# A change to a kernel

A Trainium2 kernel in raw Bass. Each change is traced through the code before it is run; then its result is given, and at the end why.

## The inputs

From the reference program:

~~~python
D_MODEL = 1024
BATCH = 1
SEQ = 128
DEPTH = 2
DEC_BATCH = 1
DEC_SEQ = 1024
PAST_LEN = 128
GRID_W = 64
N_EVEN = (DEPTH + 1) // 2
N_ODD = DEPTH // 2
EPS = 1e-6
RET_HEADS = 4
RET_DK = 128
RET_DV = 128
RET_CHUNK = 128
ROPE_BASE = 10000.0
GMLP_GROUPS = 4
GMLP_CH = 128
GMLP_CHUNK = 128
AB_SPLITS = (RET_HEADS * RET_DK, RET_HEADS * RET_DK, RET_HEADS * RET_DV, RET_HEADS * RET_DV, GMLP_GROUPS * GMLP_CH, GMLP_GROUPS * GMLP_CH)
AB_IN = sum(AB_SPLITS)
AB_OUT = RET_HEADS * RET_DV + GMLP_GROUPS * GMLP_CH
D_RNN = D_MODEL
LRU_BLOCKS = 8
LRU_BS = D_RNN // LRU_BLOCKS
LRU_C = 8.0
CONV_W = 4
CONV_PAD_L = 2
CONV_PAD_R = 1
D_FF = 4 * D_MODEL
kernel_name = 'hybrid_retention_gmlp_rglru_dit_step'
~~~

The reference program's inputs, by name, type and shape:

~~~text
x_prompt: float32 [1, 128, 1024]
x_sample: float32 [1, 1024, 1024]
c: float32 [1, 1024]
c_ctx: float32 [1024]
state_ret_fwd: float32 [1, 1, 4, 128, 128]
state_ret_bwd: float32 [1, 1, 4, 128, 128]
state_lru_fwd: float32 [1, 1, 1024]
state_lru_bwd: float32 [1, 1, 1024]
mod_w: float32 [2, 1024, 6144]
mod_b: float32 [2, 6144]
norm_mix: float32 [2, 1024]
norm_mlp: float32 [2, 1024]
mlp_w1: float32 [2, 1024, 4096]
mlp_w2: float32 [2, 4096, 1024]
ab_w_in: float32 [1, 1024, 3072]
ab_w_out: float32 [1, 1024, 1024]
ret_decay_fwd: float32 [1, 4]
ret_decay_bwd: float32 [1, 4]
gmlp_ws: float32 [1, 4, 128, 128]
gmlp_bs: float32 [1, 4, 128]
lru_w_in: float32 [1, 1024, 2048]
lru_conv_w: float32 [1, 4, 1024]
lru_conv_b: float32 [1, 1024]
lru_gate_a_w: float32 [1, 2, 8, 128, 128]
lru_gate_a_b: float32 [1, 2, 1024]
lru_gate_x_w: float32 [1, 2, 8, 128, 128]
lru_gate_x_b: float32 [1, 2, 1024]
lru_lambda: float32 [1, 2, 1024]
lru_w_out: float32 [1, 1024, 1024]
final_norm: float32 [1024]
~~~

## The kernel

This version passes the check below. Parts that the changes do not touch are left out, as marked.

~~~python
from contextlib import ExitStack
import numpy as np
import concourse.bass as bass
from concourse import mybir
F32 = mybir.dt.float32
F32R = mybir.dt.float32r
ALU = mybir.AluOpType
ACT = mybir.ActivationFunctionType
ds = bass.ds
P = 128
D_MODEL = 1024
LAT = 1024
CTX = 128
TOK = LAT + CTX
BANKS = 3
CH = TOK // BANKS
NCH = TOK // P
LCH = LAT // P
KT = D_MODEL // P
# ... lines 20 to 38 left out
BLK_UNITS, BLK_ITEMS, BLK_MINIS = 2, 6, 4
# ... lines 40 to 42 left out
class Place:
    def __init__(self, units, items, minis):
        self.units, self.items, self.minis = units, items, minis
    def after(self, units, items, minis):
        return Place(self.units + units, self.items + items, self.minis + minis)
AT_MIX = [Place(0, START_ITEMS, START_ITEMS), None]
AT_OUT = [AT_MIX[0].after(HEADS * HEAD_UNITS, HEADS * HEAD_ITEMS, HEADS * HEAD_MINIS), None]
AT_MLP = [AT_OUT[0].after(KT, KT, 0), None]
AT_MIX[1] = AT_MLP[0].after(GROUPS * GRP_UNITS, GROUPS * GRP_ITEMS, GROUPS * GRP_MINIS)
AT_OUT[1] = AT_MIX[1].after(KT * BLK_UNITS, KT * BLK_ITEMS, KT * BLK_MINIS)
AT_MLP[1] = AT_OUT[1].after(KT, KT, 0)
AT_END = AT_MLP[1].after(GROUPS * GRP_UNITS, GROUPS * GRP_ITEMS, GROUPS * GRP_MINIS)
UNITS = AT_END.units
H_NORM = (0, 2 * KT, 3 * KT, 5 * KT)
H_MIX = (KT, 4 * KT)
MIX_ORDER = ((0, 1, 2, 4, 5, 6, 3, 7), tuple(range(KT)))
LATE = (2, 1)
class Steps:
    def __init__(self):
        self.base, self.n, self.loop, self.per = 0, 0, None, 0
    def enter(self, loop, per):
        self.base, self.n, self.loop, self.per = self.base + self.n, 0, loop, per
# ... lines 65 to 67 left out
    def done(self):
        self.n += 1
        return self.base + self.n if self.loop is None else self.loop * self.per + (self.base + self.n)
def build(nc, a):
    with ExitStack() as ctx:
# ... lines 73 to 78 left out
        def sb(name, shape, at=None, dtype=F32):
            size = 4 * int(np.prod(shape))
            return nc.alloc_sbuf_tensor_at(name, [P] + list(shape), dtype, offset=region(size) if at is None else at)
# ... lines 82 to 84 left out
        mix = sb("mix", [KT, TOK], x_at)
# ... lines 86 to 125 left out
        rate = [tile_at(1, "rate_f"), tile_at(3, "rate_b")]
        gated = [tile_at(2, "gated_f"), tile_at(4, "gated_b")]
        gelu_gate = tile_at(5, "gelu_gate")
        work = [tile_at(6, "work_f"), tile_at(7, "work_b")]
# ... lines 130 to 171 left out
        x_spill = nc.dram_tensor("x_spill", (P, KT * TOK), F32, kind="Internal").ap()
        def sem(name):
            return ctx.enter_context(nc.semaphore(name))
# ... lines 175 to 177 left out
        unit_done = sem("unit_done")
# ... lines 179 to 196 left out
        sq_added = sem("sq_added")
        gained_ready = sem("gained_ready")
        ssq_done = sem("ssq_done")
        ssq_read = sem("ssq_read")
        rstd_ready = sem("rstd_ready")
        scaled = sem("scaled")
        relu_ready = sem("relu_ready")
        activated = sem("activated")
        part_hi = sem("part_hi")
        h_ready = sem("h_ready")
        x_spilled = sem("x_spilled")
        x_back = [sem("x_back_first"), sem("x_back_rest")]
        projected = sem("projected")
        k_ready = sem("k_ready")
        q_ready = sem("q_ready")
        o_var = sem("o_var")
        o_root = sem("o_root")
        o_ready = sem("o_ready")
        vf_root = sem("vf_root")
        vf_ready = sem("vf_ready")
        gm_out = sem("gm_out")
        state_in = sem("state_in")
        state_out = sem("state_out")
        relu2_ready = sem("relu2_ready")
        hid_part_hi = sem("hid_part_hi")
        hid_ready = sem("hid_ready")
# ... lines 223 to 229 stand in the diff
        gate_landed = sem("gate_landed")
        tanh_ready = sem("tanh_ready")
        root_ready = sem("root_ready")
        lru_done = sem("lru_done")
        stored = sem("stored")
        passed = sem("passed")
        powers_used = sem("powers_used")
        act_exp = sem("act_exp")
        under_root = sem("under_root")
        act_step = sem("act_step")
        dve_step = sem("dve_step")
        def by_bank(t):
            return t.rearrange("p (c t) -> p c t", c=BANKS)
        def whole(s):
            return psum[:, s, :, 0:CH]
        def part(s, n):
            return psum[:, s, n // 3, n % 3 * P:(n % 3 + 1) * P]
        def chunk(t, n):
            return t[:, n * P:(n + 1) * P]
        def tile_of(t, k):
            return t[:, k, :] if isinstance(k, int) else t[:, ds(k, 1), :].rearrange("p a t -> p (a t)")
        def col(t, n):
            return t[:, n:n + 1] if isinstance(n, int) else t[:, ds(n, 1)]
        def at(i, per, c):
            return c if i is None else i * per + c
        def tokens(t):
# ... lines 256 to 264 left out
        def item_out(eng, i, per, c):
            eng.wait_ge(read_out[c % 2], at(i, per // 2, c // 2 + 2))
# ... lines 267 to 293 left out
        def _(sp):
            sp.nop().then_inc(state_out, 32)
# ... lines 296 to 312 left out
            def out_proj(l, w, mods=()):
                for c in range(KT):
# ... lines 315 to 318 left out
                    if c == 1:
                        sp.wait_ge(h_ready, H_MIX[l] + 3)
                        sp.dma_start(x[:, 0:3, :].rearrange("p k t -> p (k t)"), x_spill[:, 0:3 * TOK]).then_inc(x_back[0], 16)
                    if c == 2:
                        sp.wait_ge(h_ready, H_MIX[l] + KT)
                        sp.dma_start(x[:, 3:KT, :].rearrange("p k t -> p (k t)"), x_spill[:, 3 * TOK:]).then_inc(x_back[1], 16)
            def mlp(l):
                u = AT_MLP[l].units
                with sp.Fori(0, GROUPS) as g:
# ... lines 328 to 342 left out
            def head(h):
                for j, section in enumerate(SECTIONS):
                    load_unit(h, HEAD_UNITS, j, cols(a["ab_w_in"][0], h * P + section * HD))
                    if j == 2:
                        sp.wait_ge(unit_done, h * HEAD_UNITS + 1)
# ... lines 348 to 352 left out
                item_out(sp, h, HEAD_ITEMS, AT_MIX[0].items + 6)
                sp.dma_start(a["new_ret_bwd"][0, 0, ds(h, 1)].rearrange("a d e -> (a d) e"), chunk(s_bwd, LCH)).then_inc(state_out, 16)
                item_out(sp, h, HEAD_ITEMS, AT_MIX[0].items + 8)
                sp.dma_start(a["new_ret_fwd"][0, 0, ds(h, 1)].rearrange("a d e -> (a d) e"), chunk(k_bwd, LCH)).then_inc(state_out, 16)
            head(0)
            with sp.Fori(1, HEADS) as h:
# ... lines 359 to 361 left out
            with sp.Fori(0, KT) as b:
                load_unit(b, BLK_UNITS, AT_MIX[1].units, cols(a["lru_w_in"][0], b * P + D_MODEL))
                load_unit(b, BLK_UNITS, AT_MIX[1].units + 1, cols(a["lru_w_in"][0], b * P))
# ... lines 365 to 371 left out
            sp.wait_ge(lru_done, 1 + KT)
            sp.dma_start(a["new_lru_fwd"][0, 0].rearrange("(b p) -> p b", p=P), lru_last[:, 0, :]).then_inc(stored, 16)
            sp.dma_start(a["new_lru_bwd"][0, 0].rearrange("(b p) -> p b", p=P), lru_last[:, 1, :]).then_inc(stored, 16)
            for n in range(NCH):
                item_out(sp, None, 0, AT_END.items + n)
                dst = a["y_sample"][0, n * P:(n + 1) * P, :] if n < LCH else a["y_prompt"][0]
                sp.dma_start(dst, y_rows[:, n, :]).then_inc(stored, 16)
            sp.wait_ge(stored, 16 * (NCH + 2))
            sp.wait_ge(state_out, 32 + 32 * HEADS)
            sp.wait_ge(x_spilled, 32)
        @block.gpsimd
        def _(pool):
            pool.nop().then_inc(split_done, 2)
            pool.memset(ones[:], 1.0).then_inc(ones_set, 1)
            pool.memset(eps[:], EPS).then_inc(ones_set, 1)
            def split(i, s):
                pool.wait_ge(raw_landed[s], at(i, 16, 16))
                if i is not None:
                    pool.wait_ge(unit_done, i * 2 + (s - 1))
                pool.sem_inc(passed, 1)
                pool.tensor_copy(w_hi[:, s, :], w_raw[:, s, :]).then_inc(hi_done, 1)
                pool.wait_ge(hi_done, at(i, 2, s + 1))
                pool.tensor_tensor(w_lo[:, s, :], w_raw[:, s, :], w_hi[:, s, :].bitcast(F32), ALU.subtract).then_inc(split_done, 1)
            def low_part(k):
                pool.wait_ge(part_hi, H_MIX[1] + k + 1)
                pool.tensor_tensor(h_lo[:, k, 0:TOK], mix[:, k, :], h_hi[:, k, 0:TOK].bitcast(F32), ALU.subtract).then_inc(h_ready, 1)
            def block_products(b, last):
                pool.wait_ge(xc_ready, b + 2)
                for d in range(2):
                    item_out(pool, b, BLK_ITEMS, AT_MIX[1].items + 3 + 2 * d)
                    pool.tensor_tensor(gated[d][:], gated[d][:], xc[:], ALU.mult).then_inc(gated_ready, 1)
# ... lines 403 to 418 stand in the diff
                block_products(b, False)
            split(first + KT - 1, 0)
            split(first + KT - 1, 1)
            block_products(KT - 1, True)
            with pool.Fori(first + KT, UNITS // 2) as i:
                split(i, 0)
                split(i, 1)
        @block.tensor
        def _(pe):
            pe.nop().then_inc(read_out[0], 1)
            pe.nop().then_inc(read_out[1], 1)
            def take_set(i, per, c):
                pe.wait_ge(read_out[c % 2], at(i, per // 2, c // 2 + 1))
                return c % 2
            def three_passes(s, tiles, hi, lo, in_hi, in_lo, width=TOK, first=True, last=True, before=None, behind=None):
                for n, k in enumerate(tiles):
                    if before:
                        before(n)
                    for w, v in ((hi[k], in_hi), (hi[k], in_lo), (lo[k], in_hi)):
                        for c in range(BANKS):
                            end = width if c == BANKS - 1 else (c + 1) * CH
                            mm = pe.matmul(psum[:, s, c, 0:end - c * CH], w, v[:, k, c * CH:end],
                                           start=(first and n == 0 and w is hi[k] and v is in_hi),
                                           stop=(last and n == len(tiles) - 1 and w is lo[k]))
                    if behind:
                        behind(n)
                return mm
# ... lines 446 to 464 left out
            def norm_waits(n):
                def before(k):
                    pe.wait_ge(h_ready, H_NORM[n] + k + 1)
# ... lines 468 to 504 left out
            I0, U0 = AT_MIX[0].items, AT_MIX[0].units
            M0 = FIRST_MODS
            def head(h):
                def big(item, unit):
                    waits = norm_waits(0) if isinstance(h, int) and unit == 0 else (None, None)
                    return project(h, HEAD_ITEMS, I0 + item, HEAD_UNITS, U0 + unit, *waits)
                def mini(item):
                    return take_set(h, HEAD_ITEMS, I0 + item)
# ... lines 513 to 516 left out
                big(0, 0).then_inc(unit_done, 1)
                big(1, 1).then_inc(unit_done, 1)
# ... lines 519 to 522 left out
                big(3, 2).then_inc(unit_done, 1)
# ... lines 524 to 528 left out
                big(5, 3).then_inc(unit_done, 1)
# ... lines 530 to 543 left out
                big(9, 4).then_inc(unit_done, 1)
# ... lines 545 to 549 left out
                item_out(pe, h, HEAD_ITEMS, I0 + 8)
# ... lines 551 to 561 left out
                big(13, 5).then_inc(unit_done, 1)
# ... lines 563 to 568 left out
                for n in range(NCH):
                    last = pe.matmul(part(s, n), chunk(kT, n), tile_of(wsT, h), start=True, stop=True)
                last.then_inc(mini_done, 1)
                mod_col(7)
            def out_proj(l):
# ... lines 574 to 576 left out
                for tiles, early in spans:
                    for c in range(2):
# ... lines 579 to 581 left out
                        def tile_ready(n):
                            if c == 0:
                                pe.wait_ge(h_ready, H_MIX[l] + n + (1 if early else KT - late + 1))
                        mm = three_passes((I + c) % 2, tiles, parts(w_hi, U + c, KT), parts(w_lo, U + c, KT), h_hi, h_lo,
                                          first=early, last=not early, before=tile_ready)
                        if not early:
                            mm.then_inc(unit_done, 1)
                for c in range(2, KT):
                    project(None, 0, I + c, 0, U + c, width=TOK).then_inc(unit_done, 1)
            def mlp(l):
                I, U = AT_MLP[l].items, AT_MLP[l].units
                def group(g):
# ... lines 594 to 598 left out
                    for j in range(GRP):
                        waits = norm_waits(2 * l + 1) if isinstance(g, int) and g == 0 and j == 0 else (None, None)
                        project(g, GRP_ITEMS, I + j, GRP_UNITS, U + j, *waits).then_inc(unit_done, 1)
# ... lines 602 to 614 left out
                    for half in range(2):
                        second(U + GRP, half, (GRP - 1,), first=False).then_inc(unit_done if half else mini_done, 1)
                    mod_col(3)
                    for j in range(1, GRP):
                        unit = U + GRP + j
                        for half in range(2):
# ... lines 621 to 623 left out
                            second(unit, half, range(GRP)).then_inc(unit_done if half else mini_done, 1)
# ... lines 625 to 627 left out
                with pe.Fori(1, GROUPS) as g:
                    group(g)
            head(0)
            with pe.Fori(1, HEADS) as h:
# ... lines 632 to 635 left out
            def lru_block(b):
                waits = norm_waits(2) if isinstance(b, int) else (None, None)
                project(b, BLK_ITEMS, I1, BLK_UNITS, U1, *waits).then_inc(unit_done, 1)
                project(b, BLK_ITEMS, I1 + 1, BLK_UNITS, U1 + 1).then_inc(unit_done, 1)
                for j in range(4):
                    s = take_set(b, BLK_ITEMS, I1 + 2 + j)
                    if j == 0:
                        pe.wait_ge(gate_landed, at(b, 64, 64))
                        pe.wait_ge(xc_ready, b + 2)
                    for c in range(BANKS):
                        last = pe.matmul(psum[:, s, c, 0:CH], gate_w[:, j, :], xc[:, c * CH:(c + 1) * CH], start=True, stop=True)
                    last.then_inc(mini_done, 1)
            lru_block(0)
            with pe.Fori(1, KT) as b:
                lru_block(b)
# ... lines 651 to 664 left out
        def _(act):
# ... lines 666 to 668 left out
            item_out(act, None, 0, 0)
# ... lines 670 to 690 left out
            def gain_tile(n, k):
# ... lines 692 to 694 left out
                if n == 0 and k >= 2:
                    act.wait_ge(h_ready, H_NORM[0] + k - 1)
                if n == 2 and k >= 1:
                    act.wait_ge(h_ready, H_NORM[2] + k)
# ... lines 699 to 710 left out
            def biased(t, b, func, scale=1.0):
                for v, c in tokens(t):
                    last = act.activation(v, v, func, bias=bias[:, b, c:c + 1], scale=scale)
                return last
            def out_proj(l):
                act.wait_ge(unit_done, AT_OUT[l].units)
                for n, k in enumerate(MIX_ORDER[l]):
                    if l == 1 and n < KT - 1:
                        continue
                    if l == 0 and k == 3:
                        item_out(act, None, 0, AT_OUT[0].items - 2)
                    if l == 0 and k in (0, 7):
                        act.wait_ge(gm_out, HEADS + (1 if k else 0))
                    if l == 1:
                        act.wait_ge(lru_done, 1 + KT)
                    act.activation(h_hi[:, k, 0:TOK], mix[:, k, :], ACT.Copy).then_inc(part_hi, 1)
                norm = 2 * l + 1
                for k in range(KT - 1):
                    item_out(act, None, 0, AT_OUT[l].items + k)
                    gain_tile(norm, k)
                    square_tile(norm, k)
                act.wait_ge(unit_done, AT_MLP[l].units)
                for k in range(KT):
                    if k == 2:
                        item_out(act, None, 0, AT_OUT[l].items + KT - 1)
# ... lines 736 to 739 left out
            def mlp(l):
                I, U, M = AT_MLP[l].items, AT_MLP[l].units, AT_MLP[l].minis
                def group(g):
                    for j in range(GRP):
                        chunks = BANKS * (l * GRP * GROUPS + j)
                        for c in range(BANKS):
# ... lines 746 to 749 left out
                            else:
                                item_out(act, g, GRP_ITEMS, I + j)
# ... lines 752 to 757 left out
                with act.Fori(0, GROUPS - 1) as g:
# ... lines 759 to 761 left out
                for k in range(KT):
                    item_out(act, None, 0, I + (GROUPS - 1) * GRP_ITEMS + GRP + k)
# ... lines 764 to 771 left out
            for n in (1, 2):
                item_out(act, None, 0, START_ITEMS - n)
# ... lines 774 to 779 left out
            def spill(norm):
                act.wait_ge(h_ready, H_NORM[norm] + KT)
                act.wait_ge(sq_added, (norm + 1) * (KT - 1))
                act.dma_start(x_spill, x[:].rearrange("p k t -> p (k t)")).then_inc(x_spilled, 16)
            spill(0)
            I0, U0, M0 = AT_MIX[0].items, AT_MIX[0].units, AT_MIX[0].minis
            with act.Fori(0, HEADS) as h:
                steps.enter(h, 9)
# ... lines 788 to 794 left out
                item_out(act, h, HEAD_ITEMS, I0)
                biased(turned, 0, ACT.Identity, float(P) ** -0.5).then_inc(activated, 1)
                act.wait_ge(activated, at(h, HEAD_UNITS, 1))
                swap().then_inc(projected, 1)
                item_out(act, h, HEAD_ITEMS, I0 + 1)
                biased(v_raw, 1, ACT.Identity).then_inc(activated, 1)
                item_out(act, h, HEAD_ITEMS, I0 + 3)
                biased(turned, 2, ACT.Identity).then_inc(activated, 1)
# ... lines 803 to 805 left out
                s = (I0 + 4) % 2
                act.activation(by_bank(v_row[:]), whole(s), ACT.Copy).then_inc(read_out[s], 1)
                act.activation(q_dec[:, 0, :], q_rows[:, 0, :], ACT.Exp, scale=col(lg, h))
                act.activation(q_dec[:, 1, :], q_rows[:, 1, :], ACT.Exp, scale=col(lg, h + HEADS)).then_inc(q_dec_ready, 1)
                item_out(act, h, HEAD_ITEMS, I0 + 5)
                biased(v_raw, 3, ACT.Silu).then_inc(activated, 1)
                item_out(act, h, HEAD_ITEMS, I0 + 9)
                biased(kT, 4, ACT.Gelu_apprx_tanh).then_inc(activated, 1)
                mini(5)
                s = (I0 + 10) % 2
                act.activation(by_bank(qT[:]), whole(s), ACT.Copy).then_inc(read_out[s], 1)
                act.wait_ge(o_var, h + 1)
                act.activation(row_rstd[:], mean_var[:, :, 1], ACT.Sqrt, bias=eps[:]).then_inc(o_root, 1)
                mini(7)
                s = (I0 + 12) % 2
                act.activation(by_bank(kT[:]), whole(s), ACT.Copy).then_inc(read_out[s], 1)
                item_out(act, h, HEAD_ITEMS, I0 + 12)
                for n in range(NCH):
                    act.activation(chunk(turned, n), chunk(kT, n), ACT.Square, accum_out=vf_sum[:, n:n + 1]).then_inc(act_step, 1)
                    summed = steps.done()
                act.wait_ge(act_step, summed)
                act.activation(vf_rstd[:], vf_sum[:], ACT.Sqrt, bias=eps[:], scale=1.0 / P).then_inc(vf_root, 1)
                item_out(act, h, HEAD_ITEMS, I0 + 13)
                biased(k_fwd, 5, ACT.Gelu_apprx_tanh).then_inc(activated, 1)
                mini(8)
                act.wait_ge(x_spilled, 16)
                s = (I0 + 14) % 2
                act.activation(by_bank(tile_of(mix, h)), whole(s), ACT.Copy).then_inc(read_out[s], 1)
            steps.leave(HEADS)
            out_proj(0)
# ... lines 836 to 856 stand in the diff
                    act.activation(rate[d][:], rate[d][:], ACT.Tanh, scale=col(lru_rate, b + d * KT)).then_inc(tanh_ready, 1)
# ... lines 858 to 863 stand in the diff
            act.activation(y_rstd[:], ssq_psum[:, 0:NCH], ACT.Sqrt, bias=eps[:], scale=1.0 / D_MODEL).then_inc(ssq_read, 1)
            act.wait_ge(y_rstd_ready, 1)
            for n in range(0, NCH, 2):
                s = (AT_END.items + n) % 2
                act.wait_ge(mini_done, AT_END.minis + n + 1)
                act.activation(y_rows[:, n, :].rearrange("p (k t) -> p k t", k=KT),
                               psum[:, s, 0:2, :].rearrange("p b (k t) -> p (b k) t", k=4), ACT.Copy,
                               scale=y_rstd[:, n:n + 1]).then_inc(read_out[s], 1)
        @block.vector
        def _(dve):
            steps = Steps()
            def after(value):
                dve.wait_ge(dve_step, value)
# ... lines 877 to 882 stand in the diff
            dve.tensor_copy(bs_all[:].rearrange("p (b g) t -> p b (g t)", b=2), psum[:, 0, 1:3, 2 * P:4 * P])
            dve.tensor_copy(sp_z[:, 2 * HEADS:24], psum[:, 0, 0, R_LAM:R_LAM + 2 * KT])
            dve.tensor_copy(sp_z[:, 0:2 * HEADS], psum[:, 0, 0, 2 * P:2 * P + 2 * HEADS]).then_inc(read_out[0], 1)
            dve.tensor_copy(ident[:], consts[:, C_ID:C_ID + P])
            dve.tensor_copy(q_rows[:].rearrange("p d t -> p (d t)"), consts[:, C_QF:C_QF + 2 * P])
            item_out(dve, None, 0, 0)
            dve.tensor_scalar(sp_neg[:], sp_z[:], -1.0, None, ALU.mult).then_inc(dve_step, 1)
            after(steps.done())
            dve.tensor_scalar(sp_max[:], sp_neg[:], 0.0, None, ALU.max).then_inc(dve_step, 1)
            after(steps.done())
            dve.tensor_tensor(sp_neg[:], sp_neg[:], sp_z[:], ALU.min).then_inc(neg_abs_ready, 1)
            dve.wait_ge(exp_ready, 1)
            dve.tensor_scalar(sp_r[:], sp_exp[:], 2.0, None, ALU.add).then_inc(dve_step, 1)
            after(steps.done())
            dve.reciprocal(sp_r[:], sp_r[:]).then_inc(dve_step, 1)
            after(steps.done())
            dve.tensor_tensor(sp_r[:], sp_exp[:], sp_r[:], ALU.mult).then_inc(dve_step, 1)
            after(steps.done())
            dve.tensor_tensor(sp_r2[:], sp_r[:], sp_r[:], ALU.mult).then_inc(dve_step, 1)
            after(steps.done())
            dve.tensor_scalar(sp_q[:], sp_r2[:], 1.0 / 15, None, ALU.mult).then_inc(dve_step, 1)
            after(steps.done())
            for odd in (13, 11, 9, 7, 5, 3):
                dve.scalar_tensor_tensor(out=sp_q[:], in0=sp_q[:], scalar=1.0 / odd, in1=sp_r2[:],
                                         op0=ALU.add, op1=ALU.mult).then_inc(dve_step, 1)
                after(steps.done())
            dve.scalar_tensor_tensor(out=sp_q[:], in0=sp_q[:], scalar=1.0, in1=sp_r[:], op0=ALU.add, op1=ALU.mult).then_inc(dve_step, 1)
            after(steps.done())
            dve.scalar_tensor_tensor(out=sp_q[:], in0=sp_q[:], scalar=2.0, in1=sp_max[:], op0=ALU.mult, op1=ALU.add).then_inc(dve_step, 1)
            after(steps.done())
# ... lines 913 to 915 left out
            def add_square(n, k):
# ... lines 917 to 919 left out
                dve.tensor_tensor(sumsq[:], sumsq[:], square(n)[:], ALU.add).then_inc(sq_added, 1)
# ... lines 921 to 923 left out
            for d, m in enumerate((C_MF, C_MB)):
                dve.tensor_tensor(exps[:, d], exps[:, d], consts[:, m:m + P].unsqueeze(1).to_broadcast([P, HEADS, P]),
                                  ALU.mult).then_inc(dve_step, 1)
                masked = steps.done()
            after(masked)
            dve.tensor_tensor(mask[:], exps[:, 0], exps[:, 1], ALU.add).then_inc(powers_used, 1)
            def mods_out(l, first, count, used):
                dve.wait_ge(mod_used, used)
                if isinstance(first, int):
                    dst, src = mod[:, l, first:first + count, :], mod_psum[:, (l * MODS + first) * 2:(l * MODS + first + count) * 2]
                    offset = par[:, R_MODB + l * MODS + first:R_MODB + l * MODS + first + count]
                else:
                    dst, src = mod[:, l, ds(first, count), :], mod_psum[:, ds(first * 2 + 2 * l * MODS, 2 * count)]
                    offset = par[:, ds(first + (R_MODB + l * MODS), count)]
                dve.tensor_tensor(dst, src.rearrange("p (m c) -> p m c", c=2), offset.unsqueeze(2).to_broadcast([P, count, 2]),
                                  ALU.add).then_inc(mod_read, 1)
            def sum_mod(i, per, c):
                dve.wait_ge(mod_used, at(i, per, c - 1))
                for half in range(2):
                    dve.wait_ge(mod_landed[half], at(i, 16 * per, 16 * (c - FIRST_MODS + 1)))
                    for k in range(KT // 2):
                        for n in range(2):
                            w, total = mod_raw[:, half, k, :], mod_sum[:, c % 2, n, :]
                            s = cond[:, n, half * KT // 2 + k:half * KT // 2 + k + 1]
                            if half + k == 0:
                                op = dve.tensor_scalar(total, w, s, None, ALU.mult)
                                op.then_inc(dve_step, 1)
                                done = steps.done()
                            else:
                                after(chain[n])
                                op = dve.scalar_tensor_tensor(out=total, in0=w, scalar=s, in1=total, op0=ALU.mult, op1=ALU.add)
                                if k == KT // 2 - 1 and n == 1:
                                    op.then_inc(mod_summed, 1)
                                    done = None
                                else:
                                    op.then_inc(dve_step, 1)
                                    done = steps.done()
                            chain[n] = done
# ... lines 962 to 965 left out
            def gains(n, batches):
                l, scale, row = n // 2, (SC1, SC2)[n % 2], (R_NMIX, R_NMLP)[n % 2]
                dve.wait_ge(mod_read, batches)
                dve.scalar_tensor_tensor(out=gain[:], in0=mod[:, l, scale:scale + KT, :], scalar=1.0,
                                         in1=par[:, row + l * KT:row + (l + 1) * KT].unsqueeze(2).to_broadcast([P, KT, 2]),
                                         op0=ALU.add, op1=ALU.mult).then_inc(gain_ready, 1)
            def low_part(k, of, before, n, width=COLS):
                dve.wait_ge(part_hi, before + n + 1)
                dve.tensor_tensor(h_lo[:, k, 0:width], of, h_hi[:, k, 0:width].bitcast(F32), ALU.subtract).then_inc(h_ready, 1)
            def reciprocals(n):
                for c in range(BANKS):
                    dve.wait_ge(ssq_read, BANKS * n + c + 1)
                    t = rstd[:, c * CH:(c + 1) * CH]
                    dve.reciprocal(t, t).then_inc(rstd_ready, 1)
                dve.wait_ge(rstd_ready, BANKS * (n + 1))
            def scale_out(s, b, dst, factor=None):
                shifts = psum[:, s, BANKS - 1, CH:CH + 2]
                if factor is None:
                    dve.tensor_copy(bias[:, b, :], shifts)
                else:
                    dve.tensor_scalar(bias[:, b, :], shifts, factor, None, ALU.mult)
                return dve.tensor_tensor(by_bank(dst[:]), whole(s), by_bank(rstd[:]), ALU.mult)
            def update(s, k, l, gate):
                for src, dst, c in pieces(s, x[:, k, :]):
                    last = dve.scalar_tensor_tensor(out=dst, in0=src, scalar=mod[:, l, gate + k, c:c + 1], in1=dst,
                                                    op0=ALU.mult, op1=ALU.add)
                return last
            def out_proj(l):
                norm = 2 * l + 1
                if l == 0:
# ... lines 996 to 1001 stand in the diff
                    if k in (0, 3):
                        dve.wait_ge(x_back[k // 3], 16 * (l + 1))
                    dve.wait_ge(unit_done, AT_OUT[l].units + k + 1)
                    update(s, k, l, G1).then_inc(read_out[s], 1)
                    if k == 0:
                        gains(norm, 1 + HEADS + GROUPS * l)
                    if k > 1:
                        add_square(norm, k - 1)
                for k in range(KT):
                    low_part(k, gained(norm, k)[:], H_NORM[norm], k)
                add_square(norm, KT - 1)
                reciprocals(norm)
            def mlp(l):
                I, U, M = AT_MLP[l].items, AT_MLP[l].units, AT_MLP[l].minis
                norm = 2 * l + 2
                def group(g, last):
                    if l == 0:
                        steps.enter(None if last else g, 14 * GRP_MODS)
                    for j in range(GRP):
                        tile = l * GRP * GROUPS + j
                        chunks = BANKS * tile
                        s = (I + j) % 2
                        dve.wait_ge(unit_done, at(g, GRP_UNITS, U + j + 1))
                        dve.wait_ge(hid_ready, at(g, BANKS * GRP, chunks + 1))
                        dve.tensor_copy(bias[:, j, :], psum[:, s, BANKS - 1, CH:CH + 2])
                        for c in range(BANKS):
                            t = slice(c * CH, (c + 1) * CH)
# ... lines 1029 to 1041 left out
                    for k in range(2 * GRP):
# ... lines 1043 to 1045 left out
                        else:
                            dve.wait_ge(unit_done, at(g, GRP_UNITS, U + GRP + k // 2 + 1))
# ... lines 1048 to 1061 left out
                with dve.Fori(0, GROUPS - 1) as g:
# ... lines 1063 to 1076 left out
            I0, U0, M0 = AT_MIX[0].items, AT_MIX[0].units, AT_MIX[0].minis
            dve.wait_ge(x_spilled, 16)
            dve.wait_ge(rope_landed, 16)
            with dve.Fori(0, HEADS) as h:
                steps.enter(h, 41 + 14 * HEAD_MODS)
                def unit(n):
                    dve.wait_ge(unit_done, at(h, HEAD_UNITS, U0 + n + 1))
# ... lines 1084 to 1087 left out
                def rotate(dst):
                    dve.tensor_tensor(dst[:, 0:LAT], turned[:, 0:LAT], rope[:, 0, :], ALU.mult).then_inc(dve_step, 1)
                    steps.done()
                    dve.tensor_tensor(swapped[:, 0:LAT], swapped[:, 0:LAT], rope[:, 1, :], ALU.mult).then_inc(dve_step, 1)
                    after(steps.done())
                    dve.tensor_tensor(dst[:, 0:LAT], dst[:, 0:LAT], swapped[:, 0:LAT], ALU.add).then_inc(dve_step, 1)
                    steps.done()
# ... lines 1095 to 1099 left out
                def all_rows(t):
                    return tile_of(t, h).unsqueeze(1).unsqueeze(1).to_broadcast([P, BANKS, BANKS, P])
                unit(0)
                s = I0 % 2
# ... lines 1104 to 1108 left out
                s = (I0 + 1) % 2
                scale_out(s, 1, v_raw).then_inc(read_out[s], 1)
                mini(0)
                s = (I0 + 2) % 2
# ... lines 1113 to 1120 left out
                s = (I0 + 3) % 2
# ... lines 1122 to 1124 left out
                rotate(qT).then_inc(dve_step, 1)
                after(steps.done())
# ... lines 1127 to 1132 left out
                s = (I0 + 5) % 2
# ... lines 1134 to 1136 left out
                s = (I0 + 6) % 2
                dve.tensor_copy(chunk(s_bwd, LCH), part(s, LCH)).then_inc(dve_step, 1)
                steps.done()
                for n in range(LCH - 1, 0, -1):
                    last = dve.scalar_tensor_tensor(out=chunk(s_bwd, n - 1), in0=chunk(s_bwd, n), scalar=col(g_chunk[:, 1, :], h),
                                                    in1=part(s, n), op0=ALU.mult, op1=ALU.add)
                    if n > 1:
                        last.then_inc(dve_step, 1)
                        after(steps.done())
                last.then_inc(read_out[s], 1)
                mini(3)
                s = (I0 + 7) % 2
# ... lines 1149 to 1151 left out
                s = (I0 + 8) % 2
                dve.tensor_copy(chunk(k_bwd, LCH), part(s, LCH)).then_inc(dve_step, 1)
                steps.done()
                for n in range(LCH - 1):
                    last = dve.scalar_tensor_tensor(out=chunk(k_bwd, n + 1), in0=s0_fwd[:] if n == 0 else chunk(k_bwd, n),
                                                    scalar=col(g_chunk[:, 0, :], h), in1=part(s, n), op0=ALU.mult, op1=ALU.add)
                    if n < LCH - 2:
                        last.then_inc(dve_step, 1)
                        after(steps.done())
# ... lines 1161 to 1163 left out
                s = (I0 + 9) % 2
# ... lines 1165 to 1167 left out
                s = (I0 + 11) % 2
                dve.tensor_copy(by_bank(v_raw[:]), whole(s)).then_inc(read_out[s], 1)
                item_out(dve, h, HEAD_ITEMS, I0 + 11)
                for n in range(NCH):
                    dve.bn_stats(stats[:, n, :], chunk(v_raw, n)).then_inc(dve_step, 1)
                    done = steps.done()
                after(done)
# ... lines 1175 to 1180 left out
                dve.reciprocal(row_rstd[:], row_rstd[:]).then_inc(dve_step, 1)
                after(steps.done())
                for n in range(NCH):
                    dve.tensor_scalar(chunk(v_raw, n), chunk(v_raw, n), mean_var[:, n, 0:1], row_rstd[:, n:n + 1],
                                      ALU.subtract, ALU.mult).then_inc(dve_step, 1)
                    done = steps.done()
                after(done)
                item_out(dve, h, HEAD_ITEMS, I0 + 10)
                dve.tensor_tensor(v_raw[:], v_raw[:], qT[:], ALU.mult).then_inc(o_ready, 1)
                dve.wait_ge(vf_root, h + 1)
                dve.reciprocal(vf_rstd[:], vf_rstd[:]).then_inc(dve_step, 1)
                after(steps.done())
                dve.tensor_tensor(by_chunk(kT[:]), by_chunk(kT[:]), vf_rstd[:].unsqueeze(2).to_broadcast([P, NCH, P]),
                                  ALU.mult).then_inc(vf_ready, 1)
                mod_sum_(6)
                unit(5)
                s = (I0 + 13) % 2
                scale_out(s, 5, k_fwd).then_inc(read_out[s], 1)
                mod_sum_(7)
                mini(9)
                s = (I0 + 15) % 2
                dve.tensor_tensor(rows(probs), whole(s).rearrange("p c (n t) -> p c n t", t=P), all_rows(bs_all),
                                  ALU.add).then_inc(read_out[s], 1)
                item_out(dve, h, HEAD_ITEMS, I0 + 15)
                dve.wait_ge(activated, at(h, HEAD_UNITS, HEAD_UNITS))
                dve.tensor_tensor(tile_of(mix, h + HEADS), probs[:], k_fwd[:], ALU.mult).then_inc(gm_out, 1)
                mods_out(0, h * HEAD_MODS + FIRST_MODS, HEAD_MODS, at(h, HEAD_MODS, FIRST_MODS + HEAD_MODS))
            steps.leave(HEADS)
            out_proj(0)
            mlp(0)
            I0, U0 = AT_MIX[1].items, AT_MIX[1].units
            dve.memset(xin[:, 0:LPAD], 0.0)
# ... lines 1213 to 1221 stand in the diff
                dve.tensor_tensor(xin[:, LPAD:LPAD + LATC * CH].rearrange("p (c t) -> p c t", c=LATC), psum[:, s, 0:LATC, 0:CH],
                                  rstd[:, 0:LATC * CH].rearrange("p (c t) -> p c t", c=LATC), ALU.mult)
                dve.tensor_tensor(xin[:, LPAD + LATC * CH:LPAD + LAT], psum[:, s, LATC, 0:LREST], rstd[:, LATC * CH:LAT], ALU.mult)
# ... lines 1225 to 1230 stand in the diff
                        if j == 0:
                            last = dve.tensor_scalar(xc[:, start:end], src, w, col(par, b + R_CONVB), ALU.mult, ALU.add)
                        else:
                            last = dve.scalar_tensor_tensor(out=xc[:, start:end], in0=src, scalar=w, in1=xc[:, start:end],
                                                            op0=ALU.mult, op1=ALU.add)
                        if j < 3:
                            last.then_inc(dve_step, 1)
                            done = steps.done()
# ... lines 1239 to 1244 stand in the diff
                scale_out(s, 1, gelu_gate).then_inc(read_out[s], 1)
                if last_block:
                    for k in range(KT - 1):
                        dve.tensor_copy(h_hi[:, k, 0:TOK], mix[:, k, :]).then_inc(part_hi, 1)
                for d in range(2):
                    dve.wait_ge(tanh_ready, at(b, 2, d + 1))
                    dve.scalar_tensor_tensor(out=work[d][:], in0=work[d][:], scalar=1.0, in1=rate[d][:],
                                             op0=ALU.add, op1=ALU.mult).then_inc(dve_step, 1)
                    after(steps.done())
                    dve.tensor_scalar(rate[d][:], work[d][:], -1.0, 1.0, ALU.mult, ALU.add).then_inc(dve_step, 1)
# ... lines 1255 to 1260 stand in the diff
                    dve.tensor_tensor(gated[d][:], work[d][:], gated[d][:], ALU.mult).then_inc(dve_step, 1)
                    after(steps.done())
# ... lines 1263 to 1277 stand in the diff
            out_proj(1)
            mlp(1)
            dve.wait_ge(ssq_read, BANKS * 4 + 1)
            dve.reciprocal(y_rstd[:], y_rstd[:]).then_inc(y_rstd_ready, 1)
            dve.wait_ge(y_rstd_ready, 1)
            for n in range(1, NCH, 2):
                s = (AT_END.items + n) % 2
                dve.wait_ge(mini_done, AT_END.minis + n + 1)
                dve.tensor_scalar(y_rows[:, n, :].rearrange("p (k t) -> p k t", k=KT),
                                  psum[:, s, 0:2, :].rearrange("p b (k t) -> p (b k) t", k=4), y_rstd[:, n:n + 1], None,
                                  ALU.mult).then_inc(read_out[s], 1)
def constants():
    i = np.arange(P, dtype=np.float64)
    ahead = i[None, :] - i[:, None]
    table = np.zeros((P, C_ALL), np.float32)
    for at, block in ((C_ID, np.eye(P)), (C_DF, np.maximum(ahead, 0)), (C_DB, np.maximum(-ahead - 1, 0)),
                      (C_MF, ahead >= 0), (C_MB, ahead < 0),
                      (C_QF, np.broadcast_to(i + 1, (P, P))), (C_QB, np.broadcast_to(P - 1 - i, (P, P)))):
        table[:, at:at + P] = block
    table[:, C_KF], table[:, C_KB] = P - 1 - i, i
    pos = np.arange(LAT)
    half = P // 2
    freq = (np.float32(ROPE_BASE) ** (-np.arange(half // 2, dtype=np.float32) / np.float32(half // 2))).astype(np.float32)
    turns = np.zeros((P, 2, LAT), np.float32)
    for part, p in enumerate((pos // GRID_W, pos % GRID_W)):
        angle = (p.astype(np.float32)[None, :] * freq[:, None]).astype(np.float64)
# ... lines 1304 to 1313 left out
def kernel(**inputs):
# ... lines 1315 to 1320 left out
    for name, value in named.items():
        arrays[f"in_{name}"] = value
        args[name] = nc.dram_tensor(f"in_{name}", value.shape, F32, kind="ExternalInput").ap()
    for name, shape in _OUTS:
        args[name] = nc.dram_tensor(f"out_{name}", shape, F32, kind="ExternalOutput").ap()
# ... lines 1326 to 1329 left out
~~~

## The check

Each version is built for the chip and then run in the instruction-level simulator with its race detector on. The run must end, and the outputs must be finite and agree with the reference within bounds. A version can fail by a data race, a semaphore race, a deadlock, NaN or inf, wrong values, a read of memory that it has not written, or a refusal by the build. The simulator fills memory that was never written with NaN and refuses most reads of bytes that still belong to an earlier tile.

## Change 1, to the kernel above

~~~diff
--- before.py
+++ after.py
@@ -223,7 +223,7 @@
         xin_ready = sem("xin_ready")
         gelu_ready = sem("gelu_ready")
         gated_ready = sem("gated_ready")
-        summed_ready = sem("summed_ready")
+        scanned = sem("scanned")
         y_rstd_ready = sem("y_rstd_ready")
         q_dec_ready = sem("q_dec_ready")
         xc_ready = sem("xc_ready")
@@ -403,16 +403,12 @@
                 if last:
                     for k in range(KT - 1):
                         low_part(k)
-                pool.wait_ge(summed_ready, b + 1)
-                pool.wait_ge(gelu_ready, b + 1)
-                pool.tensor_tensor(tile_of(mix, b), work[1][:], gelu_gate[:], ALU.mult).then_inc(lru_done, 1)
             first = AT_MIX[1].units // 2 + 1
             split(None, 0)
             split(None, 1)
             with pool.Fori(1, first) as i:
                 split(i, 0)
                 split(i, 1)
-            pool.wait_ge(x_spilled, 32)
             with pool.Fori(0, KT - 1) as b:
                 split(b + first, 0)
                 split(b + first, 1)
@@ -836,21 +832,22 @@
             mlp(0)
             spill(2)
             I0, U0, M0 = AT_MIX[1].items, AT_MIX[1].units, AT_MIX[1].minis
-            with act.Fori(0, KT) as b:
-                item_out(act, b, BLK_ITEMS, I0)
+            def conv_bias(i, n):
+                item_out(act, i, BLK_ITEMS, I0 + n * BLK_ITEMS)
                 for c, (start, size) in enumerate(((LPAD, LAT), (CTX0 + LPAD, CTX))):
                     t = xin[:, start:start + size]
                     last = act.activation(t, t, ACT.Identity, bias=bias[:, 0, c:c + 1])
                 last.then_inc(xin_ready, 1)
-                item_out(act, b, BLK_ITEMS, I0 + 1)
-                biased(gelu_gate, 1, ACT.Gelu_apprx_tanh).then_inc(gelu_ready, 1)
-                act.wait_ge(lru_done, b + 1)
+            def lru_block(b, last_block):
                 for j in range(4):
                     d, kind = j // 2, j % 2
                     s = (I0 + 2 + j) % 2
+                    if kind == 0:
+                        act.wait_ge(scanned, at(b, 2, d + 1))
                     act.wait_ge(mini_done, at(b, BLK_MINIS, M0 + j + 1))
                     act.activation(by_bank((gated if kind else rate)[d][:]), whole(s), ACT.Sigmoid,
                                    bias=col(par, b + ((R_GX if kind else R_GA) + d * KT))).then_inc(read_out[s], 1)
+                act.wait_ge(lru_done, b + 1)
                 for d in range(2):
                     item_out(act, b, BLK_ITEMS, I0 + 2 + 2 * d)
                     act.activation(work[d][:], rate[d][:], ACT.Exp, scale=col(lru_fall, b + d * KT)).then_inc(act_exp, 1)
@@ -858,6 +855,14 @@
                 for d in range(2):
                     act.wait_ge(under_root, at(b, 2, d + 1))
                     act.activation(work[d][:], work[d][:], ACT.Sqrt, scale=-1.0).then_inc(root_ready, 1)
+                if not last_block:
+                    conv_bias(b, 1)
+                item_out(act, b, BLK_ITEMS, I0 + 1)
+                biased(gelu_gate, 1, ACT.Gelu_apprx_tanh).then_inc(gelu_ready, 1)
+            conv_bias(None, 0)
+            with act.Fori(0, KT - 1) as b:
+                lru_block(b, False)
+            lru_block(KT - 1, True)
             out_proj(1)
             mlp(1)
             act.wait_ge(ssq_done, BANKS * 4 + 1)
@@ -877,6 +882,7 @@
             for start_at_one in (relu2_ready, hid_ready, gm_out, lru_done):
                 dve.nop().then_inc(start_at_one, 1)
             dve.nop().then_inc(mod_summed, 2)
+            dve.nop().then_inc(scanned, 2)
             dve.wait_ge(mini_done, 1)
             dve.tensor_copy(par[:], psum[:, 0, 0, 0:2 * P])
             dve.tensor_copy(wsT[:].rearrange("p (b g) t -> p b (g t)", b=2), psum[:, 0, 1:3, 0:2 * P])
@@ -996,6 +1002,7 @@
                     for n, k in enumerate(MIX_ORDER[l]):
                         low_part(k, mix[:, k, :], H_MIX[l], n, TOK)
                 else:
+                    dve.wait_ge(h_ready, H_MIX[l] + KT - 1)
                     low_part(KT - 1, mix[:, KT - 1, :], H_MIX[l], KT - 1, TOK)
                 for k in range(KT):
                     s = (AT_OUT[l].items + k) % 2
@@ -1213,9 +1220,9 @@
             dve.memset(xin[:, LPAD + LAT:CTX0 + LPAD], 0.0)
             dve.memset(xin[:, CTX0 + LPAD + CTX:], 0.0).then_inc(xc_ready, 1)
             runs = ((0, LAT, 0), (LAT, TOK, CTX0))
-            def lru_block(b, last_block):
-                steps.enter(None if last_block else b, 17)
-                dve.wait_ge(unit_done, at(b, BLK_UNITS, U0 + 1))
+            def convolution(i, n):
+                b = n if i is None else i + n
+                dve.wait_ge(unit_done, at(i, BLK_UNITS, U0 + n * BLK_UNITS + 1))
                 dve.wait_ge(xc_ready, b + 1)
                 s = I0 % 2
                 dve.tensor_copy(bias[:, 0, :], psum[:, s, BANKS - 1, CH:CH + 2])
@@ -1225,6 +1232,8 @@
                 dve.tensor_tensor(xin[:, CTX0 + LPAD:CTX0 + LPAD + CTX], psum[:, s, LATC, LREST:CH], rstd[:, LAT:TOK],
                                   ALU.mult).then_inc(read_out[s], 1)
                 dve.wait_ge(xin_ready, b + 1)
+                if n:
+                    dve.wait_ge(gated_ready, at(i, 2, 2 * n))
                 for j in range(4):
                     for start, end, row in runs:
                         src, w = xin[:, row + j:row + j + end - start], col(par, b + (R_CONVW + j * KT))
@@ -1239,6 +1248,8 @@
                     if j < 3:
                         after(done)
                 last.then_inc(xc_ready, 1)
+            def lru_block(b, last_block):
+                steps.enter(None if last_block else b, 10 if last_block else 16)
                 dve.wait_ge(unit_done, at(b, BLK_UNITS, U0 + 2))
                 dve.wait_ge(lru_done, b + 1)
                 s = (I0 + 1) % 2
@@ -1255,6 +1266,8 @@
                     after(steps.done())
                     dve.scalar_tensor_tensor(out=work[d][:], in0=work[d][:], scalar=2.0, in1=work[d][:],
                                              op0=ALU.subtract, op1=ALU.mult).then_inc(under_root, 1)
+                if not last_block:
+                    convolution(b, 1)
                 for d in range(2):
                     dve.wait_ge(root_ready, at(b, 2, d + 1))
                     dve.wait_ge(gated_ready, at(b, 2, d + 1))
@@ -1263,15 +1276,23 @@
                     for start, end, _row in runs:
                         step = 1 if d == 0 else -1
                         first = col(par, b + (R_LF, R_LB)[d]) if start == 0 else 0.0
-                        dve.tensor_tensor_scan(work[d][:, start:end][:, ::step], rate[d][:, start:end][:, ::step],
-                                               gated[d][:, start:end][:, ::step], first, ALU.mult, ALU.add).then_inc(dve_step, 1)
-                        scanned = steps.done()
-                after(scanned)
+                        last = dve.tensor_tensor_scan(work[d][:, start:end][:, ::step], rate[d][:, start:end][:, ::step],
+                                                      gated[d][:, start:end][:, ::step], first, ALU.mult, ALU.add)
+                        if start == 0:
+                            last.then_inc(dve_step, 1)
+                            steps.done()
+                    last.then_inc(scanned, 1)
+                dve.wait_ge(scanned, at(b, 2, 4))
                 dve.tensor_copy(col(lru_last[:, 0, :], b), work[0][:, TOK - 1:TOK])
                 dve.tensor_copy(col(lru_last[:, 1, :], b), work[1][:, LAT:LAT + 1]).then_inc(dve_step, 1)
                 after(steps.done())
-                dve.tensor_tensor(work[1][:], work[1][:], work[0][:], ALU.add).then_inc(summed_ready, 1)
+                dve.tensor_tensor(work[1][:], work[1][:], work[0][:], ALU.add).then_inc(dve_step, 1)
+                after(steps.done())
+                dve.wait_ge(gelu_ready, b + 1)
+                dve.tensor_tensor(tile_of(mix, b), work[1][:], gelu_gate[:], ALU.mult).then_inc(lru_done, 1)
                 steps.leave(1 if last_block else KT - 1)
+            convolution(None, 0)
+            dve.wait_ge(x_spilled, 32)
             with dve.Fori(0, KT - 1) as b:
                 lru_block(b, False)
             lru_block(KT - 1, True)
~~~

### Trace

1. Hunks in order.
 - Semaphore `summed_ready` is replaced by `scanned`.
 - Pool loses its `mix` product, its waits on `summed_ready` and `gelu_ready`, and `wait_ge(x_spilled, 32)`.
 - ACT gets `conv_bias` (xin, bias column 0, `xin_ready`). Its gelu moves to the end of the block, `lru_done` moves behind the sigmoids, and `scanned` guards rate/gated. The last block is peeled.
 - The vector engine presets `scanned` to 2.
 - `out_proj(1)` on the vector engine waits for `h_ready`.
 - `lru_block` is split into `convolution(i, n)` and the rest, with step counts 16 and 10. The convolution of the next block sits between the under-root and root phases.
 - The scans increment `scanned`, and the vector engine now writes `mix` and `lru_done`. `x_spilled` is waited for after the first convolution.

2. Does 16/10 match the `dve_step` increments? In the convolution `if j < 3:` sits inside the `runs` loop, so it gives 3 × 2 = 6. The tanh loop gives 2 per direction, 4. The old second loop gave 3 per direction, 6, plus 1 copy: 6+4+6+1 = 17, the old constant. New: 6+4+(1 product + 1 first scan)×2+1 copy+1 add = 16, and without a convolution 10. Both agree.

3. `convolution(None, 0)` calls `steps.done()` outside any `enter` of its own. The body of `leave` is left out. The last group of `mlp(0)` entered with `None`, so `done` gives base + n, and the next `enter` sets base to `self.base + self.n`, absorbing the 6. The counts carry over unless `leave` does something odd, which the printed lines do not suggest.

4. `scanned` values: start 2. ACT waits `at(b, 2, d + 1)`: block 0 needs 1 and 2, met at once. Block 1 needs 3 and 4, which are the two scans of block 0. Block 7 needs 15 and 16, from block 6. The vector engine's `at(b, 2, 4)` is 4 at b=0 and 18 at b=7, both scans of the same block. All increments come from one engine. The Trainium skill's VectorE page warns that its drain does not make same-engine reads safe, so the wait before the `lru_last` copies is needed and present. The bytes TOK-1 and LAT both come from the second run, the one that counts `scanned`.

5. Can ACT overwrite rate or gated too early, now that `lru_done` is later? Rate[d] and gated[d] of block b-1 are last used by scan d. The first-run scan counts only `dve_step`, but the second-run scan follows it on the same queue, which the Trainium skill's PSUM page calls strict FIFO for VectorE. Pool's product on gated was awaited through `gated_ready` before the scan. Exp writes `work[d]` after `lru_done >= b+1`, and `lru_done` now fires after the final product that reads `work[1]`. Nothing is left open.

6. In block 0, could the earlier sigmoid hit bytes that the MLP still uses? The sigmoid waits for `mini_done`. That matmul waits for `xc_ready >= 2`, which `convolution(None, 0)` gives after all earlier vector work, and PE's earlier work precedes it too. The aliasing of `tile_at` is left out. No printed path is loosened there.

7. xin and xc while the previous block is alive: convolution 1 runs in block 0. It waits `unit_done >= U0+3`, `xc_ready >= 2`, `xin_ready >= 2` and `gated_ready >= 2`. Readers of the old xc are the PE gate matmuls, which come before unit U0+2 in PE order, and Pool's two products, covered by `gated_ready`. For a middle trip i=3 the values are U0+9, 5, 5 and 8. For i=6 they are U0+15, 8, 8 and 14. Could xin or xc share bytes with `work`? The pads of xin are zeroed once and must survive every block, and xc was already read by Pool while ACT could write `work`. The old schedule already needed both apart.

8. Bias columns. Column 0 is overwritten after `xin_ready` of the previous convolution. Column 1 and `gelu_gate` are rewritten in block b+1 behind `lru_done >= b+2`, an increment that follows `wait_ge(gelu_ready, b + 1)`. So the delayed gelu has finished.

9. Is there a cycle? Block b, ACT: sigmoids, Exp/Tanh, Sqrt, `conv_bias(b, 1)`, gelu. Vector: gate scale-out, tanh phase, convolution b+1, root phase, gelu wait. The convolution needs `xin_ready` from ACT, which first needs both `under_root`, issued before the convolution. `conv_bias` needs item I0+6 read, which the convolution does before its `xin_ready` wait. PE's unit b+1 needs I0+4 and its second unit I0+5, both read by ACT's sigmoids. The weights are split by Pool before `block_products(b)`, on `unit_done` of block b. Gate matmul j=1 of b+1 needs item I0+7 read, which the vector engine does in block b+1 after its own `lru_done`; ACT has already delivered the gelu of b. Every edge points backward. The SP gate loads are left out.

10. `read_out` order: I0+6 is counted by the vector engine from within block b. PE wrote that set only after I0+4 was read, so the increment cannot come before ACT's. Concurrent reads of I0+5 by ACT use the other set's banks. `item_out(None, ..., I0)` gives I0//2+2 and `(b, 1)` gives 3b+I0//2+5, both right.

11. `mix` shares bytes with `x`. The spill DMA is awaited by `dve.wait_ge(x_spilled, 32)` before any block, replacing Pool's wait. The product reads `work[1]` behind `after(steps.done())`. In the last block the copies read mix 0..6 after `lru_done >= 8` = 1 + 7, so tile 6 has landed. Pool's `low_part` reads them behind `part_hi`.

12. Semaphore order at the tail: Pool adds 7 to `h_ready` and the vector engine the eighth. Formerly Pool's final `mix` product came after its low parts and ordered them. Now `wait_ge(h_ready, H_MIX[l] + KT - 1)` does. Pool's low parts need `part_hi` and, ahead of them in its queue, the splits' waits, `xc_ready` and the gated items, so no cycle forms. ACT's `part_hi` number 8 waits for `lru_done >= 9`, after the seven copies. SP's reload at +3 and +8 stays behind all readers.

13. Names and operands: the local `scanned = steps.done()` is gone, so the closure sees the semaphore. `last` is assigned before use. Peeled calls pass integer 7 through `at` and `col`, which accept it. The new product has three SBUF operands on the vector engine, legal, and `tile_of(mix, b)` handles both index kinds.

14. Weighing: no fault was found. The riskiest new access is convolution b+1 overwriting xc while block b is unfinished, closed by `dve.wait_ge(gated_ready, at(i, 2, 2 * n))` together with `unit_done`. The residue is hidden SP gate loading and `leave`. The forecast is a pass.

Verdict before the run: it passes the check (chance of passing: 87 in 100).

### Result

The version passed the check.

## Why change 1 passed

A near version failed with a semaphore race:

~~~text
SemaphoreRace: DVE (I-10099) increments semaphore 142:h_ready from 39 to 40 and is not ordered after PE (I-5032)'s wait for it >= 33, which can be met by Pool (I-1025) (incremented it to 33) and also by this update: on hardware the wait may pass after either.
~~~

From that version to this one:

~~~diff
--- before.py
+++ after.py
@@ -1003,4 +1003,5 @@
                         low_part(k, mix[:, k, :], H_MIX[l], n, TOK)
                 else:
+                    dve.wait_ge(h_ready, H_MIX[l] + KT - 1)
                     low_part(KT - 1, mix[:, KT - 1, :], H_MIX[l], KT - 1, TOK)
                 for k in range(KT):
~~~

The easiest place to break was the removal of Pool's `mix` product. In the old code the last one followed Pool's seven low parts, and its `lru_done` increment led to `act.wait_ge(lru_done, 1 + KT)`, then to ACT's last `part_hi`, then to the vector engine's `low_part(KT - 1, ...)`. That chain put the eighth `h_ready` increment behind Pool's seven.

Now the vector engine writes `mix` itself, so `lru_done` can reach 9 before Pool has finished its low parts; it still needs only Pool's gated products, through `gated_ready`. `H_MIX[1]` is 32: Pool's seven low parts raise `h_ready` to 39 and the vector engine's to 40. Without the extra line, the last increment could come before Pool's first, and PE's `pe.wait_ge(h_ready, H_MIX[l] + n + ...)` at 33 could be met by it although Pool's first low part is not written. The near version's message names exactly this: DVE going from 39 to 40, PE waiting for 33, Pool having incremented to 33.

`dve.wait_ge(h_ready, H_MIX[l] + KT - 1)` waits for 39, so DVE's update follows all seven of Pool's. The rule follows from the message and the repair: an update that could also meet a wait must be ordered after that wait or, as here, after the updates that are meant to meet it. The rest of the reordering holds by `scanned`, `gated_ready`, `lru_done` and the other waits traced above, such as those on `gelu_ready` and `x_spilled`.

The trace in hindsight. Step 12 decided it: it saw that "Pool's final `mix` product came after its low parts and ordered them" and that the new wait replaces that order. Recounted: 16 and 10 vector steps, `scanned` 18 at block 7, the waits U0+9, 5, 5 and 8 at i=3, and 3b+I0//2+5.

Step 14 ranked the `xc` overwrite as riskiest; the near version shows that the `h_ready` order is at least as fragile.

Steps 3, 6, 7 and 9 leaned in part on left-out lines: `leave`, the aliasing of buffers and the gate loads. The pass settles these for the simulator; a chip run is not run.

To carry over. When a change moves an engine's last product elsewhere, list the orderings that product's semaphore carried for that engine's earlier instructions. Where two engines increment one counter, check that the later engine's increment waits for the earlier engine's full count, or is ordered after each wait that it could otherwise meet.
